# A change to a kernel

A Trainium2 kernel in raw Bass. Each change is traced through the code before it is run; then its result is given, and at the end why.

## The inputs

From the reference program:

~~~python
D_MODEL = 1024
BATCH = 1
SEQ = 512
DEPTH = 1
DEC_BATCH = 1
DEC_SEQ = 64
PAST_LEN = 256
CHUNK = 64
QBLOCK = 128
HEAD_DIM = 64
H_SPARSE = D_MODEL // 256
H_STICK = (3 * D_MODEL) // 512
H_DIFF = (3 * D_MODEL) // 512
DIFF_QK = HEAD_DIM // 2
W_SPARSE = H_SPARSE * HEAD_DIM
W_STICK = H_STICK * HEAD_DIM
W_DIFF = H_DIFF * HEAD_DIM
MIX_WIDTH = W_SPARSE + W_STICK + W_DIFF
N_IDX_HEADS = 8
IDX_DIM = 64
TOPK_MAX = 256
N_EXPERTS = 64
TOP_K = 8
D_EXPERT = D_MODEL // 8
EXPERT_GROUP = 8
ROUTED_SCALE = 2.5
RMS_EPS = 1e-6
PROJ_SIZES = (W_SPARSE, W_SPARSE, W_SPARSE, N_IDX_HEADS * IDX_DIM, IDX_DIM, N_IDX_HEADS,
              W_STICK, W_STICK, W_STICK, W_DIFF, W_DIFF, W_DIFF)
PROJ_SPLITS = tuple(sum(PROJ_SIZES[:i + 1]) for i in range(len(PROJ_SIZES) - 1))
D_PROJ = sum(PROJ_SIZES)
kernel_name = 'hybrid_streaming_encoder_dsa_stick_diff_moe_step'
_drawn_inputs = setup_inputs
def setup_inputs(seed: int = 0) -> dict:
    key = jax.random.key(seed)
    ks = jax.random.split(key, 23)
    def nrm(k, shape, scale=1.0):
        return jax.random.normal(k, shape, jnp.float32) * scale
    d, f, e = D_MODEL, D_EXPERT, N_EXPERTS
    return {
        'x_prompt': nrm(ks[0], (BATCH, SEQ, d)),
        'x_sample': nrm(ks[1], (DEC_BATCH, DEC_SEQ, d)),
        'cache_sparse_kv': nrm(ks[2], (DEPTH, DEC_BATCH, PAST_LEN, 2, H_SPARSE, HEAD_DIM)),
        'cache_sparse_kidx': nrm(ks[3], (DEPTH, DEC_BATCH, PAST_LEN, IDX_DIM)),
        'cache_stick_kv': nrm(ks[4], (DEPTH, DEC_BATCH, PAST_LEN, 2, H_STICK, HEAD_DIM)),
        'cache_diff_kv': nrm(ks[5], (DEPTH, DEC_BATCH, PAST_LEN, 2, H_DIFF, HEAD_DIM)),
        'c_prompt': nrm(ks[6], (BATCH, d)),
        'c_sample': nrm(ks[7], (DEC_BATCH, d)),
        'w_ada': nrm(ks[8], (DEPTH, d, 6 * d), 0.5 * d ** -0.5),
        'b_ada': nrm(ks[9], (DEPTH, 6 * d), 0.02),
        'w_in': nrm(ks[10], (DEPTH, d, D_PROJ), d ** -0.5),
        'w_out': nrm(ks[11], (DEPTH, MIX_WIDTH, d), MIX_WIDTH ** -0.5),
        'lam_diff': nrm(ks[12], (DEPTH, 4, DIFF_QK), 0.1),
        'subln_diff': 1.0 + nrm(ks[13], (DEPTH, HEAD_DIM), 0.02),
        'w_router': nrm(ks[14], (DEPTH, d, e), d ** -0.5),
        'b_router': nrm(ks[15], (DEPTH, e), 0.01),
        'w_e_gate': nrm(ks[16], (DEPTH, e, d, f), d ** -0.5),
        'w_e_up': nrm(ks[17], (DEPTH, e, d, f), d ** -0.5),
        'w_e_down': nrm(ks[18], (DEPTH, e, f, d), f ** -0.5),
        'w_s_gate': nrm(ks[19], (DEPTH, d, f), d ** -0.5),
        'w_s_up': nrm(ks[20], (DEPTH, d, f), d ** -0.5),
        'w_s_down': nrm(ks[21], (DEPTH, f, d), f ** -0.5),
        'g_final': 1.0 + nrm(ks[22], (d,), 0.02),
    }
def setup_inputs(seed=0):
    import zlib
    import numpy as np
    out = dict(_drawn_inputs(seed))
    spreads = {}
    factors = {'cache_stick_kv': 2.892, 'subln_diff': 5.39, 'g_final': 2.827}
    for name, (base, spread) in spreads.items():
        noise = np.random.default_rng([zlib.crc32(name.encode()), seed]).standard_normal(out[name].shape)
        drawn = base * np.exp(spread * noise) if base else spread * noise
        out[name] = __import__('jax').numpy.asarray(drawn.astype(out[name].dtype))
    for name, factor in factors.items():
        out[name] = (out[name] * factor).astype(out[name].dtype)
    return out
~~~

## The kernel

This version passes the check below. Parts that the changes do not touch are left out, as marked.

~~~python
from contextlib import ExitStack
import numpy as np
import concourse.bass as bass
from concourse import mybir
F32 = mybir.dt.float32
F32R = mybir.dt.float32r
BF16 = mybir.dt.bfloat16
U32 = mybir.dt.uint32
ALU = mybir.AluOpType
ACT = mybir.ActivationFunctionType
P = 128
D = 1024
KD = D // P
N_PROMPT, N_SAMPLE, PAST = 512, 64, 256
NT = N_PROMPT + N_SAMPLE
# ... lines 16 to 19 left out
H_A, H_B, H_C = 4, 6, 6
# ... lines 21 to 68 left out
def assign_slots():
    free, signals, holds, slot_for = dict(FIRST_FREE), {s: 0 for s in FIRST_FREE}, {s: None for s in FIRST_FREE}, {}
    signals[0] = 1
    for i, (kind, _, first) in enumerate(PLACES):
        last = (first + PLACE_OF.count(i) - 1) // 4
        among = [s for s in (RANK_SLOTS if kind == "rank" else OVER_SLOTS) if last < SLOT_END.get(s, N_STEPS)]
# ... lines 75 to 88 left out
SLOPE_C = [2.0 ** (-8.0 * (i + 1) / H_C) for i in range(H_C)]
# ... lines 90 to 99 left out
         + [(n, i) for n in ("qa", "ka", "va") for i in range(2)]
         + [(n, i) for n in ("qb", "kb", "vb", "qc", "kc", "vc") for i in range(3)])
N_IN = len(TILES)
# ... lines 103 to 108 stand in the diff
    return P * (t + 1) if t < 4 else N_KEYS_S
def make_schedule():
    tile = {n: i for i, n in enumerate(TILES)}
# ... lines 112 to 122 left out
    def project_with_ada(k):
        n = next(ada, None)
        s.extend([("ada", n), ("proj", tile[k]), ("turn", n)] if n is not None else [("proj", tile[k])])
# ... lines 126 to 134 left out
        for _ in range((3, 3, 4, 2)[t - 1]):
            project([tiles.pop(0)])
    s.append(("cache", "a", 0))
# ... lines 138 to 145 stand in the diff
            if m is not None:
                s.append(("ada", m))
            if i < n:
                s.extend([("qk",) + pairs[i], ("max",) + pairs[i]])
            if norms and norms[0][0] == "root":
                s.append(norms.pop(0))
            if m is not None:
# ... lines 153 to 158 stand in the diff
                s.append(("pt",) + pairs[i - 2])
            early = pairs[0][0] == "c"
            if early and i == n + 1:
                s.append(("out", 0, 3, 4))
            if i >= 3:
                s.append(("pv",) + pairs[i - 3])
            if early and i == n:
                s.append(("out", 0, 0, 3))
            if early and i == n + 2:
                s.append(("out", 0, 4, 6))
            if i >= 3:
                last = pairs[i - 3]
                if last[0] == "c" and last[2] == 4:
                    s.append(("square", last[1]))
                    norms = [("means", last[1]), ("root", last[1]), ("scale", last[1])]
                    if i == n + 2:
                        s.extend(norms[:1] + [("out", 0, 6, 7), ("out", 1, 0, 3)] + norms[1:])
                elif norms:
                    s.append(norms.pop(0))
        assert not fill
    softmax_pairs([("a", hp, t) for t in (1, 2, 3, 4, 0) for hp in range(H_A // 2)], TILES[20:26])
# ... lines 180 to 184 left out
    for i in range(len(units) + 4):
# ... lines 186 to 190 left out
                s.append(("pad",) + units[i + 1])
        if 1 <= i <= len(units):
            s.append(("sp",) + units[i - 1])
# ... lines 194 to 200 stand in the diff
    return step[2:] or (0, 1)
N_FIRST = 4
def SHIFT(k):
    return 4 * (k // 2) + k % 2
class Ring:
# ... lines 206 to 209 left out
    def use(self, key, fills=1, among=None):
# ... lines 211 to 217 left out
    def wait_free(self, eng, key):
        b, before, _ = self.at[key]
        if before:
            eng.wait_ge(self.free[b], before)
    def wait_full(self, eng, key, fill=1):
        b, _, fills = self.at[key]
        eng.wait_ge(self.full[b], fills + fill)
    def wait_taken(self, eng, key):
        b, before, _ = self.at[key]
        eng.wait_ge(self.free[b], before + 1)
    def fill(self, ins, key):
# ... lines 229 to 231 left out
def build(nc, io):
    ctx = ExitStack()
    with ctx:
# ... lines 235 to 238 left out
        bank = [ctx.enter_context(nc.psum_tensor(f"bank{i}", [P, 512], F32)) for i in range(8)]
# ... lines 240 to 263 left out
        o_t = ea("o_t", [P, KD, NT])
        resid = ea("resid", [P, KD, NT])
        feat2 = ea("feat2", [P, 8, NT])
        v_t = ea("v_t", [P, 2, NT])
# ... lines 268 to 326 left out
        x5 = at("x5", [P, 5, D], H0)
        g1_bc = at("g1_bc", [P, 2, D], after("x5"))
# ... lines 329 to 333 left out
        w_out_sb = at("w_out_sb", [P, KD, D], W0)
# ... lines 335 to 397 left out
        before = at("before", [N_EXPERTS, N_EXPERTS], after("ident_bf"))
# ... lines 399 to 436 left out
        sq_ready, sq_used, log_ready, rstd_ready = sem("sq_ready"), sem("sq_used"), sem("log_ready"), sem("rstd_ready")
# ... lines 438 to 449 left out
        o_full, o_free = sem("o_full"), sem("o_free")
# ... lines 451 to 460 left out
        wout_in, x5_in, mod_in, end_in, r_in = sem("wout_in"), sem("x5_in"), sem("mod_in"), sem("end_in"), sem("r_in")
        wo_full, part_ready, wo_added, inv_ready = (
            sem("wo_full"), sem("part_ready"), sem("wo_added"), sem("inv_ready"))
# ... lines 464 to 490 left out
        o_uses, n_o = {}, 0
        def maps_of(pair):
            g, hp, t = pair
# ... lines 494 to 496 left out
        for step in SCHEDULE:
# ... lines 498 to 511 left out
            elif kind in ("cache", "means"):
# ... lines 513 to 515 left out
            if kind == "pv" or (kind == "av" and step[3] == 0):
                o_uses[step] = n_o
                n_o += 1
        score_bank, tr_bank, o_bank = bank[2:5] + bank[1:2], bank[5:7], bank[7]
        assert [step[1] for step in SCHEDULE if step[0] == "proj" and halves_of(step)[-1]] == list(range(N_IN))
        stage_order = [("w", 0)]
        for step in SCHEDULE:
# ... lines 523 to 532 left out
        def wait_stage(eng, item):
            eng.wait_ge(w_in_s[stage_no[item] % 4], stage_value[item])
        def staged(item):
            return w_stage[:, stage_no[item] % 4]
        def index_of(kinds):
            return {st: i for i, st in enumerate(x for x in SCHEDULE if x[0] in kinds)}
        score_no = index_of(("score",))
        pair_no = {st[1:]: i for st, i in index_of(("qk",)).items()}
        stick_no = {st[1:]: i for st, i in index_of(("z",)).items()}
# ... lines 542 to 544 left out
        rows_steps = [x for x in SCHEDULE if x[0] == "rows"]
        k_fill = {}
        for st in rows_steps:
            if TILES[st[1]][0][0] == "k":
                k_fill[st] = len(k_fill)
        map_no, n_maps = {}, 0
        for st in SCHEDULE:
            if st[0] == "qk":
                for key in maps_of(st[1:]):
# ... lines 554 to 557 left out
        def v_of(group):
            return v_rows[1 if group in ("b", "s") else 0]
        def cache_slot(group):
# ... lines 561 to 566 stand in the diff
        def cache_blocks(g, part):
            nf = {"i": 1, "a": 2, "b": 3, "c": 3}[g]
            return [(f, t) for f in range(nf) for t in range(2)][4 * part:4 * part + 4]
# ... lines 570 to 579 left out
        row_sources = [st[1] for st in rows_steps if TILES[st[1]][0] in ("ki", "va", "vb", "vc")]
        def map_rows(key):
            g, h, t, m = key
            w = QK_C if g == "c" else HD
            return slice(HD * (h % 2) + w * m, HD * (h % 2) + w * m + w)
# ... lines 585 to 602 left out
        for st in SCHEDULE:
            if st[0] == "pad":
                slot = (st[2] % 2, stick_no[st[1:]] % 2)
                n = len(pad_no)
                pad_no[st[1:]] = n
                if slot in at:
                    pad_before[n] = at[slot]
                at[slot] = st[1:]
        def split_low(eng, e, n):
            eng.wait_ge(w_hi_ready, n + 1)
# ... lines 613 to 620 left out
        def wait_weights(eng, place):
            n, signals, _ = SLOT_FOR[place]
            eng.wait_ge(slot_in[n], 16 * signals)
        def wait_slot_free(eng, place):
            n, _, last = SLOT_FOR[place]
# ... lines 626 to 638 stand in the diff
        def out_bank(i):
            return bank[(i + 1) % 4]
        def wait_attention_out(eng):
            for i in range(2):
                eng.wait_ge(k_rows_out[i], 32 * len([n for n in k_fill.values() if n % 2 == i]))
            eng.wait_ge(rows_out, 32 * 8)
# ... lines 645 to 651 left out
        def constants(pool, first):
            g = nc.gpsimd
            n = 0 if first else 2
# ... lines 655 to 659 left out
            def masked(t, fill0, pattern, cm, op, fill):
                made(g.memset(t, fill0))
                made(g.affine_select(out=t, in_=t, compare_op=op, fill=fill, base=0, pattern=pattern,
                                     channel_multiplier=cm))
            if first:
# ... lines 665 to 682 left out
        def _(sp):
            sp.dma_start(vec[:, :], io["vec"]).then_inc(vec_in, 16)
            for i in range(4):
                sp.dma_start(o_t[:, 2 * i:2 * i + 2, :], io["x_t"][:, 2 * i:2 * i + 2, :]).then_inc(x_in[i], 16)
# ... lines 687 to 692 left out
            for i, item in enumerate(stage_order):
# ... lines 694 to 696 left out
                if i >= 4:
                    before, n_before = stage_order[i - 4]
# ... lines 699 to 707 left out
            sp.dma_start(w_out_sb[:, :, :], io["w_out"][0].rearrange("(k p) e -> p k e", p=P)).then_inc(wout_in, 16)
            sp.dma_start(x5[:, 0:4, :], io["x_prompt"].rearrange("b (t p) d -> p (b t) d", p=P)).then_inc(x5_in, 16)
            sp.dma_start(x5[0:N_SAMPLE, 4, :], io["x_sample"][0]).then_inc(x5_in, 16)
# ... lines 711 to 713 left out
            for s in range(2):
                sp.dma_start(g1_bc[:, s, :], mod_rows_of(0, s)).then_inc(mod_in, 16)
            for s in range(2):
                sp.dma_start(sc2_bc[:, s, :], mod_rows_of(2, s)).then_inc(mod_in, 16)
            sp.wait_ge(c_normed, 3)
            wait_attention_out(sp)
            for s in range(2):
                sp.dma_start(sh2_bc[:, s, :], mod_rows_of(1, s)).then_inc(mod_in, 16)
# ... lines 722 to 724 left out
            for t in range(5):
                c0, n = tokens(t)
                sp.wait_ge(h2_ready, t + 1)
                sp.dma_start(x_dram[c0:c0 + n, :], h2_rows[0:n, t, :]).then_inc(h2_out, 16)
# ... lines 729 to 754 left out
            def load_pairs(t):
                c0, n = tokens(t)
                i = END_ORDER.index(t)
                if t == 3:
                    sp.wait_ge(sum_full, 2 * (END_ORDER.index(0) + 1))
# ... lines 760 to 766 left out
            def store_y(i):
                t = END_ORDER[i]
                c0, n = tokens(t)
# ... lines 770 to 781 left out
        def _(pool):
# ... lines 783 to 791 left out
            def load_cache(g):
# ... lines 793 to 798 left out
                before = {"a": ("cache", "i", 0), "b": ("cache", "a", 0), "c": ("cache", "b", 1)}[g]
                tr.wait_full(pool, before)
# ... lines 801 to 837 left out
            def scale_second(key):
                g, hp, t = key
# ... lines 840 to 895 left out
            for m in range(2):
                qk.wait_full(pool, ("c", H_C - 1, 4, m))
# ... lines 898 to 906 left out
            iota = dict(allow_small_or_imprecise_dtypes=True)
            made(g.tensor_copy(ident_bf[:, :], ident[:, :]))
            made(g.memset(before[:, :], 1.0))
            made(g.affine_select(out=before[:, :], in_=before[:, :], compare_op=ALU.is_gt, fill=0.0, base=0,
                                 pattern=[[1, N_EXPERTS]], channel_multiplier=-1))
            made(g.tensor_copy(before_bf[:, :], before[:, :]))
            made(g.iota(token_value[:, :], pattern=[[-TOP_K, NT]], base=PAIR_END, channel_multiplier=0, **iota))
            made(g.memset(same_token[:, :], 1.0))
            made(g.affine_select(out=same_token[:, :], in_=same_token[:, :], compare_op=ALU.is_gt, fill=0.0, base=1,
                                 pattern=[[-TOP_K, P // TOP_K]], channel_multiplier=1))
            made(g.affine_select(out=same_token[:, :], in_=same_token[:, :], compare_op=ALU.is_gt, fill=0.0, base=TOP_K,
# ... lines 918 to 931 left out
            first = 0
            by_block = lambda t, n: t[:, :].rearrange("p (g u) -> p g u", g=N_BLOCKS)[:, :, first:first + n]
            for kind, k in BLOCK:
                n = units_of(kind, k)
                made(g.iota(by_block(unit_rank if kind == "rank" else unit_over, n), pattern=[[1, N_BLOCKS], [0, n]],
                            base=N_BLOCKS * k, channel_multiplier=0, **iota))
                step = 0 if kind == "rank" else PART * BEYOND
                made(g.iota(by_block(unit_start, n), pattern=[[step, N_BLOCKS], [PART, n]], base=N_BLOCKS * step * k,
# ... lines 940 to 946 stand in the diff
            made(g.tensor_copy(strict[:, :], x_got[:, 0, 0:NT]))
            made(g.memset(x_got[:, :, :], 0.0))
            def gather(i):
# ... lines 950 to 986 left out
        def _(act):
# ... lines 988 to 997 left out
            def inverse_root(logs):
                act.wait_ge(log_ready, logs)
                nc.scalar.activation(rstd[:, :], log_ms[:, :], ACT.Exp, scale=-0.5).then_inc(rstd_ready, 1)
            def root():
                act.wait_ge(means_full, 1)
                for b in range(2):
                    nc.scalar.activation(log_ms[:, HALF * b:HALF * b + HALF], bank[b][:, 0:HALF], ACT.Ln,
                                         scale=-1.0 / D, bias=eps_col[:, 0:1]).then_inc(log_ready, 1)
# ... lines 1006 to 1094 left out
            for step in SCHEDULE:
# ... lines 1096 to 1134 left out
                elif kind == "pt":
                    g, hp, t = key
# ... lines 1137 to 1150 left out
                elif kind == "pv" and key[0] == "c":
                    g, hp, t = key
                    c0, rows = tokens(t)
                    act.wait_ge(o_full, pair_no[key] + 1)
                    nc.scalar.copy(o_t[:, MIX[g] + hp, c0:c0 + rows], o_bank[:, 0:rows]).then_inc(o_free, 1)
                elif kind == "square":
# ... lines 1157 to 1159 left out
                    else:
                        tr.wait_full(act, ("means", key[0] - 1))
                    act.wait_ge(o_free, o_uses[("pv", "c", key[0], 4)] + 1)
                    nc.scalar.activation(c_sq, o_t[:, MIX["c"] + key[0], :], ACT.Square).then_inc(c_squared, 1)
                elif kind == "root":
# ... lines 1165 to 1170 left out
                    step = ("means", i)
                    nc.scalar.activation(log_ms[:, 0:N_PROMPT], bank[0][:, 0:N_PROMPT], ACT.Ln, scale=1.0 / HD,
                                         bias=eps_col[:, 0:1]).then_inc(log_ready, 1)
# ... lines 1174 to 1193 left out
            def mean_root(t):
                n = tokens(t)[1]
                chain(nc.scalar.activation(squares[0:n, :], x5[0:n, t, :], ACT.Square, accum_out=ms[0:n, t:t + 1]))
# ... lines 1197 to 1199 left out
            def h2_half(t):
                c0, n = tokens(t)
                act.wait_ge(h2_turned, 2 * t + 1)
                nc.scalar.copy(h2_t[:, 0:4, c0:c0 + n], bank[4][:, 0:4 * n].rearrange("p (k c) -> p k c", k=4))\
                    .then_inc(h2t_act, 1)
                if t == 4:
                    act.wait_ge(h2_turned, 2 * t + 2)
                    nc.scalar.copy(h2_t[:, 4:8, c0:c0 + n], bank[5][:, 0:4 * n].rearrange("p (k c) -> p k c", k=4))\
                        .then_inc(h2t_act, 1)
            def exp_logits(t):
                n = tokens(t)[1]
                act.wait_ge(logit_full, t + 1)
# ... lines 1212 to 1218 stand in the diff
                if t > 1:
                    exp_logits(t - 2)
            exp_logits(3)
# ... lines 1222 to 1282 left out
        def _(pe):
# ... lines 1284 to 1345 left out
            pe.wait_ge(log_ready, 2)
            def turn_rows(step):
                n = step[1]
                name, j = TILES[n]
                src = v_t[:, row_sources.index(n) % 2, :] if n in row_sources else feat(SLOT[name] + j)
# ... lines 1351 to 1365 left out
            def wait_rows(name):
                for st in rows_steps:
                    if TILES[st[1]][0] == name:
                        for half in range(2):
                            tr.wait_taken(pe, st + (half,))
# ... lines 1371 to 1378 left out
            def out_early(i, k0, k1):
                t, c = divmod(i, 2)
                c0, n = tokens(t)
                if (i, k0) == (0, 0):
                    pe.wait_ge(wout_in, 16)
                    pe.wait_ge(o_free, o_uses["pv", "c", 0, 0])
                if k0 == 0:
                    b = score_bank.index(out_bank(i))
                    pe.wait_ge(qk_free[b], qk.uses[b])
                if k1 > MIX["c"]:
                    pe.wait_ge(c_normed, k1 - MIX["c"])
# ... lines 1390 to 1395 stand in the diff
                    project(step[1], halves_of(step))
                elif kind == "ada":
                    modulation(step[1])
# ... lines 1399 to 1410 left out
                elif kind == "score":
# ... lines 1412 to 1415 left out
                    r = slice(HD * (h % 2), HD * (h % 2) + HD)
                    qk.wait_free(pe, step)
                    b = qk.bank(step)
                    c0, rows = tokens(t)
                    ins, = key_products([(score_bank[b], feat(SLOT["qi"] + h // 2)[r, c0:c0 + rows], feat(SLOT["ki"])[r, :],
                                          cache_t[r, cache_slot("i"), 0, :])], t)
                    ins.then_inc(qk_full[b], 1)
                elif kind == "qk":
                    g, hp, t = key
# ... lines 1425 to 1430 left out
                    c0, rows = tokens(t)
                    for k in maps_of(key):
                        qk.wait_free(pe, k)
                    done = key_products([(score_bank[qk.bank(k)], feat(SLOT["q" + g] + hp)[map_rows(k), c0:c0 + rows],
                                          feat(SLOT["k" + g] + hp)[map_rows(k), :], cache_t[map_rows(k), cache_slot(g), hp, :])
                                         for k in maps_of(key)], t)
                    for k, ins in zip(maps_of(key), done):
                        qk.fill(ins, k)
                elif kind == "pt":
                    g, hp, t = key
                    rows, n = tokens(t)[1], keys(t)
                    for e in range(2):
                        pe.wait_ge(p_ready, 2 * pair_no[key] + e + 1)
                        tr.wait_free(pe, step + (e,))
                        out, p = tr_bank[tr.bank(step + (e,))], map_at((g, 2 * hp + e, t, 0))
# ... lines 1446 to 1449 left out
                        tr.fill(ins, step + (e,))
                elif kind == "pv":
                    g, hp, t = key
# ... lines 1453 to 1461 left out
                    if o_uses[step]:
                        pe.wait_ge(o_free, o_uses[step])
                    nb = (n + P - 1) // P
                    for j in range(nb):
                        w = min(P, n - P * j)
                        kt = j if t < 4 else (4 + j)
                        for e in range(2):
                            h, r = 2 * hp + e, slice(HD * e, HD * e + HD)
# ... lines 1470 to 1479 stand in the diff
                        pe.wait_ge(proj_taken, 2 * N_IN)
                    mm(bank[0][:, 0:N_PROMPT], two_heads[:, :], c_sq[:, 0:N_PROMPT], start=True, stop=True)\
                        .then_inc(means_full, 1)
# ... lines 1483 to 1485 left out
                elif kind == "z":
# ... lines 1487 to 1497 left out
                    else:
                        rows = stick_rows(key)
                        r = slice(HD * h, HD * h + HD)
                        for i in range(H_B // 2):
                            k_s = (feat(SLOT["kb"] + i)[r, N_PROMPT:NT] if j == 2
                                   else cache_t[r, cache_slot("b"), i, P * j:P * j + P])
                            ins = mm(score_bank[b][0:rows, HD * i:HD * i + HD], k_s,
                                     feat(SLOT["qb"] + i)[r, N_PROMPT:NT], start=(i == 0), stop=(i == H_B // 2 - 1),
                                     skip_group_check=True)
                    ins.then_inc(qk_full[b], 1)
                elif kind == "acc":
# ... lines 1509 to 1513 left out
                    add = dict(start=False, skip_group_check=True)
                    mm(out[0:rows, 0:w], neg_tri[0:rows, 0:rows], softplus(key)[0:rows, :], stop=False, **add)
                    if g == "b":
                        if j == 2:
                            mm(out[:, P:w], neg_ones[:, :], softplus(stick_key[u - 1])[:, 0:w - P], stop=False, **add)
                        elif j < 2:
                            pe.wait_ge(run_ready, 2 * h + 2 - j)
                            mm(out[:, P:w], neg_ones[:, :], run[:, j, 0:w - P], stop=False, **add)
                        ins = mm(out[:, 0:P], ident[:, :], diag_neg[:, :], stop=True, **add)
                    else:
                        for back in range(1, 3 - j):
                            later = N_SAMPLE if j + back == 2 else P
                            ins = mm(out[0:rows, 0:w], neg_ones[0:later, 0:rows], softplus(stick_key[u - back])[0:later, :],
                                     stop=(j + back == 2), **add)
                        if j == 2:
                            ins = mm(out[0:rows, 0:w], ident[0:rows, 0:rows],
                                     diag_neg_s[:, :, :].rearrange("p h q -> p (h q)"), stop=True, **add)
                    ins.then_inc(qk_full[b], 1)
                elif kind == "av":
# ... lines 1533 to 1539 left out
                    if (g == "b" and j == 3) or (g == "s" and j == 2):
                        use = o_uses[("av", g, h, 0)]
                        if use:
                            pe.wait_ge(o_free, use)
                    if g == "b":
                        r = slice(HD * (h % 2), HD * (h % 2) + HD)
                        ins = mm(o_bank[r, P * j:N_PROMPT], v_of(g)[:, j, HD * h:HD * h + HD], a_t[:, u % 2, 0:w],
                                 start=(j == 3), stop=(j == 0), skip_group_check=True)
                    else:
                        r = slice(HD * h, HD * h + HD)
                        for i in range(H_B // 2):
                            hh = 2 * i + h
                            ins = mm(o_bank[r, HD * i:HD * i + HD],
                                     v_of(g)[0:rows, 4 + j, HD * hh:HD * hh + HD], a_t[0:rows, u % 2, HD * i:HD * i + HD],
                                     start=(j == 2 and i == 0), stop=(j == 0 and i == H_B // 2 - 1),
                                     skip_group_check=True)
                    ins.then_inc(av_done, 1)
            pe.wait_ge(wout_in, 16)
            pe.wait_ge(c_normed, 3)
            pe.wait_ge(o_free, n_o)
# ... lines 1560 to 1562 left out
                pe.wait_ge(tr_free[b], tr.uses[b])
            wait_attention_out(pe)
            def out_product(t):
# ... lines 1566 to 1572 stand in the diff
                                     start=(k == 0), stop=(k == KD - 1))
                            if k == KD - 1:
                                ins.then_inc(wo_full, 1)
                    return
# ... lines 1577 to 1586 stand in the diff
                pe.wait_ge(h2_ready, t + 1)
                if t:
                    pe.wait_ge(h2t_act, t)
# ... lines 1590 to 1595 left out
            def route(t):
                c0, n = tokens(t)
# ... lines 1598 to 1603 left out
                for k in range(KD):
                    ins = mm(bank[6 + t % 2][0:n, 0:N_EXPERTS], h2_t[:, k, c0:c0 + n], r_w[:, k, :],
                             start=(k == 0), stop=(k == KD - 1))
                ins.then_inc(logit_full, 1)
            def turn_mask(t):
                c0, n = tokens(t)
# ... lines 1610 to 1612 left out
                out = bank[7][0:N_EXPERTS, c0:c0 + n] if t < 4 else bank[4][0:N_EXPERTS, 0:n]
# ... lines 1614 to 1621 left out
            def place(t):
                c0, n = tokens(t)
                if t < 4:
                    ins = mm(bank[2][0:N_EXPERTS, c0:N_PROMPT], mask[0:n, t, :], strict[0:n, 0:N_PROMPT - c0],
                             start=(t == 0), stop=(t == 3), skip_group_check=True)
                    if t == 3:
                        ins.then_inc(place_full, 1)
                ins = mm(bank[5][0:N_EXPERTS, 0:N_SAMPLE], mask[0:n, t, :], strict[0:n, N_PROMPT - c0:NT - c0],
                         start=(t == 0), stop=(t == 4), skip_group_check=True)
# ... lines 1631 to 1640 left out
            def turn_lists(i, out):
                a, n = LIST_TILES[i]
                pe.wait_ge(listed, i + 1)
                for b in range(4):
                    ins = mm(out[PART * b:PART * b + PART, 0:n // 4], lists[0:n, i, :], ident[0:n, b:n:4], start=True,
                             stop=True, skip_group_check=True)
# ... lines 1647 to 1660 left out
            def shared_product(m, out, a, z, k0=0, k1=KD):
                for k in range(k0, k1):
                    ins = mm(out, slot0[:, 2 * P * k + P * m:2 * P * k + P * m + P], h2_t[:, k, a:z],
                             start=(k == 0), stop=(k == KD - 1), skip_group_check=True)
                if k1 == KD:
                    ins.then_inc(su_full, 1)
# ... lines 1667 to 1678 stand in the diff
                count(t)
            pe.wait_ge(tables, N_TABLES + 3)
            for t in range(4):
# ... lines 1682 to 1693 left out
            mm(bank[3][0:N_EXPERTS, 64:65], before[:, :], n_more[:, :], start=True, stop=True).then_inc(begins_full, 1)
# ... lines 1695 to 1715 left out
            for t in range(5):
                c0, n = tokens(t)
                ins = mm(bank[3][0:n, N_EXPERTS * (t + 3):N_EXPERTS * (t + 4)], mask_t[:, c0:c0 + n], before_bf[:, :],
# ... lines 1719 to 1721 left out
            for t in range(5):
                c0, n = tokens(t)
                if t in (0, 4):
                    pe.wait_ge(shid_ready, 1 + t // 4)
                for c in range(2):
                    if t:
                        pe.wait_ge(sd_taken, 2 * t + c - 1)
                    mm(bank[4 + c][0:n, :], hid_s[:, c0:c0 + n], slot0[:, 2 * D + 512 * c:2 * D + 512 * c + 512],
# ... lines 1730 to 1759 left out
            def down(i):
# ... lines 1761 to 1766 left out
                for c in range(2):
                    for b, place_no in enumerate(places_of(i)):
                        r = slice(PART * b, PART * b + PART)
                        ins = mm(bank[4 + 2 * (i % 2) + c][r, :], hid_t[:, i % 2, r],
                                 slot_of(place_no)[:, 2 * D + 512 * c:2 * D + 512 * c + 512], start=True, stop=True,
                                 skip_group_check=True)
# ... lines 1773 to 1789 left out
            for i, t in enumerate(END_ORDER):
# ... lines 1791 to 1793 left out
                for q in range(4):
                    pe.wait_ge(pairs_in[q], 16 * (i + 1))
                    for c in range(2):
                        for g in groups_of(t, q):
                            r = slice(PART * (g // 2), PART * (g // 2) + PART)
                            ins = mm(bank[2 * (i % 2) + c][r, :], weights[:, g0 + g, :],
                                     pairs_of(t)[:, g, 512 * c:512 * c + 512], start=(g % 2 == 0), stop=(g % 2 == 1),
                                     skip_group_check=True)
# ... lines 1802 to 1804 left out
        def _(dve):
# ... lines 1806 to 1851 left out
            v.tensor_tensor(of_stream[:, :], of_stream[:, :], ident[:, 96:98], ALU.add).then_inc(streams_cleared, 1)
# ... lines 1853 to 1858 left out
            for k in range(KD):
                v.tensor_tensor(o_t[:, k, :], o_t[:, k, :], rstd[:, :], ALU.mult).then_inc(norm_ready, 1)
# ... lines 1861 to 1883 left out
            def reciprocals(key):
                g, hp, t = key
# ... lines 1886 to 1888 left out
                dve.wait_ge(exp_ready, map_no[g, 2 * hp + 1, t, 1] + 1)
                for e in range(2):
                    v.reciprocal(p_rec[0:rows, stat(key, e), :], p_sum[0:rows, stat(key, e), :]).then_inc(rec_ready, 1)
            for step in SCHEDULE:
# ... lines 1893 to 1922 left out
                elif kind == "max":
                    g, hp, t = key
# ... lines 1925 to 1928 left out
                    for e in range(2):
                        h = 2 * hp + e
                        if g == "a":
                            tab = bias[0:rows, e, 0:n]
                            dr = dist[0:rows, d0:d0 + n]
                            if i:
                                before = pair_key[i - 1]
                                qk.wait_taken(dve, (g, 2 * before[1] + e, before[2], 0))
                            if t:
                                dve.wait_ge(picked, t)
                                chain(v.scalar_tensor_tensor(out=tab, in0=dr, scalar=-SLOPE_A[h] / SCALE_A,
                                                             in1=pick[t][0:rows, :], op0=ALU.mult, op1=ALU.add))
# ... lines 1941 to 1948 left out
                        for m in range(2 if g == "c" else 1):
                            k = (g, h, t, m)
                            qk.wait_full(dve, k)
                            qk.take(v.tensor_tensor_reduce(out=map_at(k)[0:rows, 0:n],
                                                           in0=score_bank[qk.bank(k)][0:rows, 0:n], in1=tab,
                                                           scale=-(SCALE_A if g == "a" else SCALE_C), scalar=3e38, op0=ALU.add,
# ... lines 1955 to 1957 left out
                elif kind == "norm":
                    g, hp, t = key
# ... lines 1960 to 1963 left out
                    for e in range(2):
                        h = 2 * hp + e
# ... lines 1966 to 1972 left out
                            chain(v.reciprocal(rec[:, 0:maps], p_sum[0:rows, stat(key, e), 0:maps]))
                            v.tensor_scalar(p[0], p[0], rec[:, 0:1], None, ALU.mult).then_inc(p_ready, 1)
                        else:
# ... lines 1976 to 1981 stand in the diff
                    dve.wait_ge(o_full, pair_no[key] + 1)
                    v.tensor_copy(o_t[:, MIX[g] + hp, c0:c0 + rows], o_bank[:, 0:rows]).then_inc(o_free, 1)
                elif kind == "scale":
                    i = key[0]
                    o = o_t[:, MIX["c"] + i, :]
# ... lines 1987 to 1998 left out
                elif kind == "sp":
# ... lines 2000 to 2019 left out
                    if g == "b" and j in (1, 2):
# ... lines 2021 to 2025 left out
                        v.tensor_tensor(run[:, j - 1, P:w], sp[:, P:w], later, ALU.add).then_inc(run_ready, 1)
                elif kind == "av" and key[2] == 0:
                    g, h, j = key
                    dve.wait_ge(av_done, stick_no[key] + 1)
                    if g == "b":
                        r = slice(HD * (h % 2), HD * (h % 2) + HD)
                        dst, src = o_t[r, MIX["b"] + h // 2, 0:N_PROMPT], o_bank[r, 0:N_PROMPT]
                    else:
                        r = slice(HD * h, HD * h + HD)
                        dst = o_t[r, MIX["b"]:MIX["c"], N_PROMPT:NT]
                        src = o_bank[r, 0:3 * N_SAMPLE].rearrange("p (i q) -> p i q", i=3)
                    v.tensor_copy(dst, src).then_inc(o_free, 1)
            wait_attention_out(dve)
            dve.wait_ge(c_normed, 3)
            dve.wait_ge(x5_in, 32)
            dve.wait_ge(mod_in, 3 * 32)
            def stream(t):
                return 0 if t < 4 else 1
            def add_out(t):
# ... lines 2045 to 2055 stand in the diff
                h = h2_rows[0:n, t, :]
                dve.wait_ge(inv_ready, t + 1)
                chain(v.scalar_tensor_tensor(out=h, in0=x5[0:n, t, :], scalar=inv[0:n, t:t + 1],
                                             in1=sc2_bc[0:n, stream(t), :], op0=ALU.mult, op1=ALU.mult))
                v.tensor_tensor(h, h, sh2_bc[0:n, stream(t), :], ALU.add).then_inc(h2_ready, 1)
            def h2_half(t):
                c0, n = tokens(t)
                dve.wait_ge(h2_turned, 2 * t + 2)
                v.tensor_copy(h2_t[:, 4:8, c0:c0 + n], bank[5][:, 0:4 * n].rearrange("p (k c) -> p k c", k=4))\
                    .then_inc(h2t_dve, 1)
            def choose(t):
# ... lines 2067 to 2071 left out
                chain(v.tensor_scalar(s, s, 1.0, None, ALU.add))
                chain(v.reciprocal(s, s))
                chain(v.tensor_tensor(k, s, b_rows[0:n, :], ALU.add))
# ... lines 2075 to 2112 left out
            for j, (a, z) in enumerate(((0, N_PROMPT), (N_PROMPT, NT))):
                dve.wait_ge(rank_full, j + 1)
                src = bank[6][0:N_EXPERTS, :] if j == 0 else bank[4][0:N_EXPERTS, 0:N_SAMPLE]
                v.scalar_tensor_tensor(out=value[:, a:z], in0=src, scalar=-1.0, in1=token_value[:, a:z], op0=ALU.mult,
                                       op1=ALU.add).then_inc(ranked, 1)
# ... lines 2118 to 2129 left out
            v.scalar_tensor_tensor(out=chosen[:, :], in0=unit_rank[:, :], scalar=rank[:, 0:1], in1=is_over[:, :],
                                   op0=ALU.is_equal, op1=ALU.add).then_inc(chosen_ready, 1)
# ... lines 2132 to 2312 left out
~~~

## The check

Each version is built for the chip and then run in the instruction-level simulator with its race detector on. The run must end, and the outputs must be finite and agree with the reference within bounds. A version can fail by a data race, a semaphore race, a deadlock, NaN or inf, wrong values, a read of memory that it has not written, or a refusal by the build. The simulator fills memory that was never written with NaN and refuses most reads of bytes that still belong to an earlier tile. The race detector takes semaphore waits and drains, with what follows from them, as order. Queue order serves between TensorE's matmuls and transposes, except in the row-tile case below; on another engine it does not order a compute instruction's write after an earlier compute instruction's read, whatever the distance. It also counts as data races, when nothing orders them, two engines on one PSUM bank and 32-partition quadrant, reads included; two matmuls from different row tiles of one tiling mode into one bank and quadrant; and two Pool instructions in which different Q7 cores both read or both write the same 16 partitions, the cores being counted from each operand's start partition. A wait on an engine's compute instruction covers its earlier compute instructions. Most reads of SBUF or PSUM bytes last written under another tensor's name are refused, padding included.

## Change 1, to the kernel above

~~~diff
--- before.py
+++ after.py
@@ -103,6 +103,11 @@
 SLOT = {"ki": 0, "qi": 1, "qa": 6, "ka": 8, "qb": 10, "kb": 13, "qc": 0, "kc": 3}
 ROWS = ("ki", "ka", "va", "kb", "vb", "kc", "vc")
 MIX = {"a": 0, "b": 2, "c": 5}
+FIRST_OUT = (2, 3, 4, 5, 6)
+FIRST_PRODUCTS = {1: [(2, 0, 2)], 2: [(2, 2, 4)], 3: [(2, 4, 5), (3, 0, 1)], 4: [(3, 1, 3)], 5: [(3, 3, 5)],
+                  6: [(4, 0, 2)], 7: [(4, 2, 5)],
+                  9: [(5, 0, 2)], 10: [(5, 2, 5)], 11: [(6, 0, 2)], 12: [(6, 2, 5)]}
+N_FIRST_OUT = len(FIRST_OUT)
 def tokens(t):
     return (P * t, P) if t < 4 else (N_PROMPT, N_SAMPLE)
 def keys(t):
@@ -138,8 +143,8 @@
     for k in tiles:
         project_with_ada(k)
     s += [("cache", "b", 0), ("cache", "b", 1)]
-    def softmax_pairs(pairs, fill=()):
-        fill, norms = [(k, b) for k in fill for b in range(2)], []
+    def softmax_pairs(pairs, fill=(), products=()):
+        fill, norms, products, summed = [(k, b) for k in fill for b in range(2)], [], dict(products), []
         n = len(pairs)
         for i in range(n + 3):
             m = next(ada, None) if i % 2 == 0 and pairs[0][0] == "a" else None
@@ -153,6 +158,9 @@
                 s.append(("turn", m))
             if 1 <= i <= n:
                 s.append(("norm",) + pairs[i - 1])
+            s.extend(("first_out", j) for j in summed)
+            s.extend(("first",) + p for p in products.get(i, ()))
+            summed = [p[0] for p in products.get(i, ()) if p[2] == MIX["c"]]
             if fill:
                 project_half(*fill.pop(0))
             if 2 <= i <= n + 1:
@@ -194,7 +202,7 @@
         if i >= 4:
             s.append(("av",) + units[i - 4])
     assert next(ada, None) is None
-    softmax_pairs([("c", hp, t) for hp in range(H_C // 2) for t in range(5)])
+    softmax_pairs([("c", hp, t) for hp in range(H_C // 2) for t in range(5)], products=FIRST_PRODUCTS)
     return s
 SCHEDULE = make_schedule()
 def halves_of(step):
@@ -561,6 +569,7 @@
             return {"i": 0, "a": 1, "b": 0, "c": 1}[group]
         def last_step(pred):
             return [x for x in SCHEDULE if pred(x)][-1]
+        first_steps = [x for x in SCHEDULE if x[0] == "first"]
         last_score = last_step(lambda x: x[0] == "score")
         last_a_pv = last_step(lambda x: x[0] == "pv" and x[1] == "a")
         last_a_qk = last_step(lambda x: x[0] == "qk" and x[1] == "a")
@@ -626,13 +635,13 @@
             if last is not None:
                 eng.wait_ge(d_full, 2 * (last_step_of(last) + 1))
             elif n in (2, 3):
-                eng.wait_ge(wo_full, 10)
+                eng.wait_ge(wo_full, N_FIRST_OUT + 10)
             elif n in (4, 5):
                 eng.wait_ge(su_full, 4)
             elif n in (0, 6):
                 eng.wait_ge(sd_full, 10)
             elif n == 7:
-                eng.wait_ge(wo_added, 10)
+                eng.wait_ge(wo_added, N_FIRST_OUT + 10)
                 eng.wait_ge(h2_ready, 5)
             elif n in (8, 9):
                 eng.wait_ge(shared_added, 2)
@@ -940,7 +949,7 @@
                             channel_multiplier=0, **iota))
                 first += n
             assert n_made == N_TABLES
-            pool.wait_ge(wo_full, 10)
+            pool.wait_ge(wo_full, N_FIRST_OUT + 10)
             made(g.memset(x_got[:, 0, 0:NT], 1.0))
             made(g.affine_select(out=x_got[:, 0, 0:NT], in_=x_got[:, 0, 0:NT], compare_op=ALU.is_gt, fill=0.0, base=0,
                                  pattern=[[1, NT]], channel_multiplier=-1))
@@ -1212,7 +1221,7 @@
                 nc.scalar.activation(score[0:n, t, :], bank[6 + t % 2][0:n, 0:N_EXPERTS], ACT.Exp,
                                      scale=-1.0).then_inc(exp_done, 1)
             for t in range(5):
-                act.wait_ge(wo_added, 2 * t + 2)
+                act.wait_ge(wo_added, N_FIRST_OUT + 2 * t + 2)
                 mean_root(t)
                 if t:
                     h2_half(t - 1)
@@ -1390,6 +1399,24 @@
                 for k in range(k0, k1):
                     mm(out_bank(i)[0:n, :], o_t[:, k, c0:c0 + n], w_out_sb[:, k, 512 * c:512 * c + 512],
                        start=(k == 0), stop=False, skip_group_check=True)
+            def out_first(step):
+                i, k0, k1 = step[1:]
+                t, c = divmod(i, 2)
+                c0, n = tokens(t)
+                before = SCHEDULE[:SCHEDULE.index(step)]
+                if step == first_steps[0]:
+                    pe.wait_ge(wout_in, 16)
+                    pe.wait_ge(o_free, o_uses["pv", "c", 0, 0])
+                if k0 == 0:
+                    if FIRST_OUT.index(i):
+                        pe.wait_ge(part_ready, FIRST_OUT.index(i))
+                    if ("means", 0) in before:
+                        pe.wait_ge(log_ready, 3)
+                for k in range(k0, k1):
+                    ins = mm(bank[0][0:n, :], o_t[:, k, c0:c0 + n], w_out_sb[:, k, 512 * c:512 * c + 512],
+                             start=(k == 0), stop=(k == MIX["c"] - 1), skip_group_check=True)
+                if k1 == MIX["c"]:
+                    ins.then_inc(wo_full, 1)
             for step in SCHEDULE:
                 kind, key = step[0], step[1:]
                 if kind == "proj":
@@ -1470,10 +1497,13 @@
                             ins = mm(o_bank[r, 0:rows], v_of(g)[0:w, kt, HD * h:HD * h + HD], turned_at(key, e)[0:w, j, 0:rows],
                                      start=(j == 0), stop=(j == nb - 1), skip_group_check=True)
                     ins.then_inc(o_full, 1)
+                elif kind == "first":
+                    out_first(step)
                 elif kind == "out":
                     out_early(*key)
                 elif kind == "means":
                     pe.wait_ge(c_squared, key[0] + 1)
+                    pe.wait_ge(part_ready, len([st for st in SCHEDULE[:SCHEDULE.index(step)] if st[0] == "first_out"]))
                     if key[0]:
                         pe.wait_ge(log_ready, 2 + key[0])
                     else:
@@ -1566,7 +1596,7 @@
                 c0, n = tokens(t)
                 if t == 4:
                     for c in range(2):
-                        pe.wait_ge(part_ready, 5 + c)
+                        pe.wait_ge(part_ready, N_FIRST_OUT + 5 + c)
                     for k in range(KD):
                         for c in range(2):
                             ins = mm(out_bank(8 + c)[n * c:n * c + n, :], o_t[:, k, c0:c0 + n], w_out_sb[:, k, 512 * c:512 * c + 512],
@@ -1577,10 +1607,11 @@
                 for c in range(2):
                     i = 2 * t + c
                     if i >= 4:
-                        pe.wait_ge(part_ready, i - 3)
-                    for k in range(max([st[3] for st in SCHEDULE if st[0:2] == ("out", i)], default=0), KD):
+                        pe.wait_ge(part_ready, N_FIRST_OUT + i - 3)
+                    k0 = MIX["c"] if i in FIRST_OUT else 0
+                    for k in range(max([st[3] for st in SCHEDULE if st[0:2] == ("out", i)], default=k0), KD):
                         ins = mm(out_bank(i)[0:n, :], o_t[:, k, c0:c0 + n], w_out_sb[:, k, 512 * c:512 * c + 512],
-                                 start=(k == 0), stop=(k == KD - 1), skip_group_check=True)
+                                 start=(k == k0), stop=(k == KD - 1), skip_group_check=True)
                     ins.then_inc(wo_full, 1)
             def turn_h2(t):
                 c0, n = tokens(t)
@@ -1667,12 +1698,12 @@
             def shared_prompt(m, k0, k1):
                 shared_product(m, bank[m][:, 0:N_PROMPT], 0, N_PROMPT, k0, k1)
             pe.wait_ge(slot_in[0], 16)
-            pe.wait_ge(part_ready, 8)
+            pe.wait_ge(part_ready, N_FIRST_OUT + 8)
             shared_prompt(0, 0, 4)
             turn_h2(4)
             route(4)
             pe.wait_ge(tables, N_TABLES)
-            pe.wait_ge(part_ready, 10)
+            pe.wait_ge(part_ready, N_FIRST_OUT + 10)
             for t in range(4):
                 turn_mask(t)
             for t in range(4):
@@ -1976,6 +2007,16 @@
                             dve.wait_ge(scaled, 2 * (i - c_pair0) + e + 1)
                             v.scalar_tensor_tensor(out=p[0], in0=p[0], scalar=rec[:, 0:1], in1=p[1], op0=ALU.mult,
                                                    op1=ALU.subtract).then_inc(p_ready, 1)
+                elif kind == "first_out":
+                    j, (t, c) = FIRST_OUT.index(key[0]), divmod(key[0], 2)
+                    cols = slice(512 * c, 512 * c + 512)
+                    if j == 0:
+                        dve.wait_ge(x5_in, 32)
+                        dve.wait_ge(mod_in, 64)
+                    dve.wait_ge(wo_full, j + 1)
+                    v.tensor_tensor(v_t[:, j % 2, 0:512], bank[0][:, :], g1_bc[:, 0, cols], ALU.mult).then_inc(part_ready, 1)
+                    dve.wait_ge(part_ready, j + 1)
+                    v.tensor_tensor(x5[:, t, cols], x5[:, t, cols], v_t[:, j % 2, 0:512], ALU.add).then_inc(wo_added, 1)
                 elif kind == "pv" and key[0] == "a":
                     g, hp, t = key
                     c0, rows = tokens(t)
@@ -2045,11 +2086,11 @@
                 n = tokens(t)[1]
                 for c in range(2):
                     i, cols = 2 * t + c, slice(512 * c, 512 * c + 512)
-                    dve.wait_ge(wo_full, i + 1)
+                    dve.wait_ge(wo_full, N_FIRST_OUT + i + 1)
                     r = slice(n * c, n * c + n) if t == 4 else slice(0, n)
                     v.tensor_tensor(part[0:n, c, :], out_bank(i)[r, :], g1_bc[r, stream(t), cols], ALU.mult)\
                         .then_inc(part_ready, 1)
-                    dve.wait_ge(part_ready, i + 1)
+                    dve.wait_ge(part_ready, N_FIRST_OUT + i + 1)
                     v.tensor_tensor(x5[0:n, t, cols], x5[0:n, t, cols], part[0:n, c, :], ALU.add).then_inc(wo_added, 1)
             def second_norm(t):
                 n = tokens(t)[1]
~~~

### Trace

1. Hunks in order.
- Constants: `FIRST_OUT` lists output halves 2 to 6, `FIRST_PRODUCTS` maps iteration numbers to `(i, k0, k1)`, and `N_FIRST_OUT` = 5.
- `softmax_pairs`: gains `products`, and emits `first_out` and then `first` after `norm`.
- Last call: passes `FIRST_PRODUCTS` for group "c".
- `first_steps`: a list of the `first` steps.
- `wait_slot_free`, the Pool wait, the ACT wait, PE and DVE waits: `wo_full`, `wo_added` and `part_ready` counts shifted by 5.
- PE `out_first`: matmuls into `bank[0]`; waits on `wout_in`, `o_free`, `part_ready`, `log_ready`; increments `wo_full`.
- PE `means`: a new `part_ready` wait before `bank[0]`.
- `out_product`: starts at k = 5 for halves in `FIRST_OUT`.
- DVE `first_out`: reads `bank[0]` and `g1_bc`, writes `v_t` and `x5`, increments `part_ready` and `wo_added`.

2. The schedule, run by hand. There are 3 × 5 = 15 pairs, so n = 15 and i runs from 0 to 17. In each iteration the printed order is `qk` and `max` of `pairs[i]`, a possible `root`, `norm` of `pairs[i - 1]`, then `first_out` for `summed`, then `first` for `products[i]`, and later `pt`, `pv` and the norms. `summed` is recomputed after both, so a half that ends in iteration i gets its `first_out` in iteration i + 1.
- i = 1: first(2,0,2). i = 2: first(2,2,4).
- i = 3: first(2,4,5), first(3,0,1); `summed` = [2], because 5 is `MIX["c"]`.
- i = 4: `qk` and `max` of pair 4, `norm` 3, first_out(2), first(3,1,3).
- i = 5: first(3,3,5). i = 6: first_out(3), first(4,0,2).
- i = 7: first(4,2,5). i = 8: first_out(4). i = 9: first(5,0,2). i = 10: first(5,2,5).
- i = 11: first_out(5), first(6,0,2). i = 12: first(6,2,5). i = 13: first_out(6).

Half 3 stands out: its first product comes one iteration before the evacuation of half 2. Halves 4, 5 and 6 begin after the evacuation they need.

3. Question: can PE pass first(3,0,1) at i = 3? `k0 == 0` holds and `FIRST_OUT.index(3)` = 1, so PE runs `pe.wait_ge(part_ready, 1)`. The printed increments of `part_ready` are in `first_out` and in `add_out`, which comes after the schedule loop. `add_out` counted from `i + 1` in the earlier version, so the semaphore starts from zero and nothing outside it adds to it. The first increment is therefore first_out(2), at i = 4 on DVE.

4. What does DVE pass before first_out(2)? DVE runs `for step in SCHEDULE`, so `max` of pair 4 comes first. Pair 4 is ("c", 0, 4). For every map of it DVE runs `qk.wait_full(dve, k)`, which waits for `self.full[b]` to reach `fills + fill`. That count comes from `qk.fill(ins, k)` in PE's `qk` step of the same pair; the expected value is one beyond the fills that came before this key in that bank, so earlier fills cannot satisfy it.

5. Where is PE's `qk` of pair 4? PE also runs `for step in SCHEDULE`, and that step is at the start of i = 4, after first(3,0,1) of i = 3. PE is held by its wait and reaches it only when `part_ready` is 1. The cycle is: PE first(3,0,1) waits for DVE first_out(2); DVE first_out(2) stands behind DVE `max` of pair 4; that waits for PE `qk` of pair 4; that stands behind PE first(3,0,1).

Could TensorE's reordering get around it? The Trainium skill's TensorE page says that only LDWEIGHTS is pulled ahead and that matmuls stay in program order; a semaphore wait at the sequencer also holds back later issue. The VectorE queue is strict FIFO. No third engine supplies either value. The cycle closes on every run.

6. Does execution get as far as that? The first `first` step waits for `o_free >= o_uses["pv", "c", 0, 0]`, which counts evacuations before group c; those are earlier in the schedule. `wout_in` is a load by SP, gated by lines left out. PE then completes half 2 with `stop` at k = 4 and increments `wo_full` to 1. Nothing printed fails earlier.

7. Remaining places. `v_t[:, j % 2]` alternates: the multiply of j = 2 overwrites what the add of j = 0 read. It waits for `wo_full >= 3`, which PE gives after `part_ready >= 2`, an increment of the multiply of j = 1, which follows the add of j = 0 on DVE; a wait covers earlier instructions, so this is ordered.

The `mod_in` wait of 64 is the total of the two `g1_bc` and two `sc2_bc` DMAs; the `sh2_bc` loads come only after `c_normed` reaches 3, so 64 means all four landed. `x5_in` of 32 is likewise the total of its two DMAs.

8. `bank[0]` between `means` and `first`. `square` of head pair 0 comes at i = 7 and `means` at i = 8, where three `first_out` steps precede it, so PE waits for 3. `root` comes early in i = 9 and first(5,0,2) waits for `log_ready >= 3`, which follows the two initial ones. ACT needs `means`, already issued. That place has no cycle. For head pair 1, index 9 is its last, so `square` is at i = 12 and `means` at i = 13, after first_out(6): the wait is 5.

`bank[0]` against the last projection's reader: `out_first` has no `proj_taken` wait of its own; the ordering would go through the c `qk` waits, which are left out, so it stays open.

9. Shifted counts. `out_product` waits `part_ready` at 5 + i - 3, and `add_out` makes 5 + i + 1 after half i. The shift is uniform, and `k0 = 5` makes `start` true on the first late product of halves 2 to 6. `x5` tiles for halves 2 to 6 are t = 1, 1, 2, 2, 3, all with 128 rows, and stream 0 fits them.

10. Weighing. The cycle of step 5 is certain on every schedule and comes at iteration 3 of group c, before any later product. The open order in step 8 is only a possibility on lines not printed. The forecast is a hang: PE waits for `part_ready` 1 while DVE waits for the scores of pair 4.

Verdict before the run: it deadlocks (chance of passing: 3 in 100).

### Result

The version deadlocked.

~~~text
DeadlockException: Deadlock detected!
simulate(): machine quiescent with 24 timeline(s) still parked — deadlock:
  core 0 I-13966: parked on SemWait { wait: SyncWait { sync_type: semaphore, id: 144, ant_name: Some("tr_full0"), wait_mode: sem_ge_imm, wait_value: Some(32), wait_reg: None }, receive_overhead_ns: 11 }
  core 0 I-2287: parked on SemWait { wait: SyncWait { sync_type: semaphore, id: 160, ant_name: Some("rec_ready"), wait_mode: sem_ge_imm, wait_value: Some(7), wait_reg: None }, receive_overhead_ns: 35 }
  core 0 I-280: parked on SemWait { wait: SyncWait { sync_type: semaphore, id: 120, ant_name: Some("c_normed"), wait_mode: sem_ge_imm, wait_value: Some(3), wait_reg: None }, receive_overhead_ns: 0 }
  core 0 I-4280: parked on SemWait { wait: SyncWait { sync_type: semaphore, id: 144, ant_name: Some("tr_full0"), wait_mode: sem_ge_imm, wait_value: Some(32), wait_reg: None }, receive_overhead_ns: 8 }
[cut]
~~~

## Trying a fix

Step 5 found this cycle. The printed waiters fit it: `tr_full0` at 32 and `rec_ready` at 7 are likely secondary, and PE's own line is cut. First(3,0,1) must follow first_out(2), so `FIRST_PRODUCTS` must start half 3 in iteration 4.

~~~diff
--- before.py
+++ after.py
@@ -105,5 +105,5 @@
 MIX = {"a": 0, "b": 2, "c": 5}
 FIRST_OUT = (2, 3, 4, 5, 6)
-FIRST_PRODUCTS = {1: [(2, 0, 2)], 2: [(2, 2, 4)], 3: [(2, 4, 5), (3, 0, 1)], 4: [(3, 1, 3)], 5: [(3, 3, 5)],
+FIRST_PRODUCTS = {1: [(2, 0, 2)], 2: [(2, 2, 4)], 3: [(2, 4, 5)], 4: [(3, 0, 3)], 5: [(3, 3, 5)],
                   6: [(4, 0, 2)], 7: [(4, 2, 5)],
                   9: [(5, 0, 2)], 10: [(5, 2, 5)], 11: [(6, 0, 2)], 12: [(6, 2, 5)]}
~~~

In iteration 4 PE now issues `qk` of pair 4 before waiting for `part_ready` 1, and `first_out` of half 2 stands before `first` of half 3, as at iterations 6 and 11. Half 3 still gets products 0 to 4, so every count holds. The hidden risks are the left-out waits in DVE `max` and `norm`, and `bank[0]` against its last projection reader; earlier row transposes likely order the latter. Chance of passing: 88 in 100.

The patched version passed the check.

The pass confirms that the cycle is gone and shows no second fault; the patched version was not run on a chip. The patch cures it: every product stays, and half 3's product 0 moves one iteration later. "`FIRST_PRODUCTS` must start half 3 in iteration 4" is too strong: with half 2 ending in iteration 3, that is the earliest iteration, and all of half 3 in iteration 5 would also keep the order. The forecast's `bank[0]` ordering guessed at left-out lines. If one of the two `tr_full0` waiters is DVE, that wait is not secondary: it is where DVE stands in the cycle.

## Why change 1 failed

The rule comes from the code: both engines follow `SCHEDULE` in order, and `summed` is filled after its own `first_out` steps are emitted, so a half's evacuation comes one iteration after its last product. The kernel before the change had no `first` steps and so no such wait. A chip would hang too (not run): the semaphore waits are real, and the Trainium skill's TensorE page lets only LDWEIGHTS move ahead.

The trace in hindsight. Step 5 decided it, with step 2's hand-run schedule. Step 10's forecast that DVE waits for the scores of pair 4 is doubtful: two instructions wait for `tr_full0` at 32, likely ACT and DVE, so DVE may have stopped earlier, at a transpose of iteration 3, which step 4 did not consider. The cycle stands either way, since `first_out(2)` lies behind either wait. Step 8's open doubt, `bank[0]` against the last projection's reader, rested on left-out lines; the patched version starts its first product in the same iteration 1 with the same waits and drew no report, which settles it for the check only. Step 6 left the SP load behind `wout_in` to unseen lines; the patched version uses that wait too and ran to the end.

To carry over. When a change threads a single-buffered product and its evacuation through one shared schedule, check for each reuse of the bank that nothing queued before the evacuation it waits for needs, directly or through another engine, work the producer issues after its wait. An evacuation step that precedes the reuse in the schedule gives this when the other waits follow the schedule too.
